# A change to a kernel

A Trainium2 kernel in raw Bass. Each change is traced through the code before it is run; then its result is given, and at the end why.

## The inputs

From the reference program:

~~~python
D_MODEL = 2048
BATCH = 1
SEQ = 256
DEPTH = 1
CHUNK = 64
D_MIX = D_MODEL
D_A = D_MIX // 2
D_B = D_MIX - D_A
GROUP_DIM = 64
N_GROUPS_A = D_A // GROUP_DIM
N_GROUPS_B = D_B // GROUP_DIM
CONV_A_WIDTH = 3
CONV_B_WIDTH = 31
D_IN = 3 * D_A + 2 * D_B
D_FF = 4 * D_MODEL
EPS = 1e-6
DEPTH_2 = 2
N_A_LAYERS = DEPTH_2 // 2
N_B_LAYERS = DEPTH_2 - N_A_LAYERS
RMS_EPS = 1e-6
E_A = D_MODEL
POOL_WINDOWS = (2, 4, 8, 16)
N_POOL_GROUPS = len(POOL_WINDOWS)
POOL_GROUP_DIM = E_A // N_POOL_GROUPS
HEAD_DIM = 128
HEADS_PER_GROUP = D_MODEL // HEAD_DIM
DILATED_PAIRS = ((128, 1), (512, 4), (2048, 16))
N_DIL_GROUPS = len(DILATED_PAIRS)
E_B = HEADS_PER_GROUP * HEAD_DIM
ROPE_THETA = 10000.0
NEG_INF = -1e30
_drawn_inputs = setup_inputs
def setup_inputs(seed=0):
    out = dict(first_inputs(seed))
    for name, value in second_inputs(seed + 1).items():
        if name != "x":
            out[name + "_2"] = value
    return out
def setup_inputs(seed=0):
    import zlib
    import numpy as np
    out = dict(_drawn_inputs(seed))
    spreads = {}
    factors = {'conv_b_bias': 2.733,
     'ln_b_gain': 5.51,
     'ln_b_bias': 6.906,
     'mix_post_gain': 3.548,
     'mlp_pre_gain': 4.074,
     'mlp_post_gain': 4.588,
     'norm_kv_2': 4.753,
     'norm_b_2': 4.571}
    for name, (base, spread) in spreads.items():
        noise = np.random.default_rng([zlib.crc32(name.encode()), seed]).standard_normal(out[name].shape)
        drawn = base * np.exp(spread * noise) if base else spread * noise
        out[name] = __import__('jax').numpy.asarray(drawn.astype(out[name].dtype))
    for name, factor in factors.items():
        out[name] = (out[name] * factor).astype(out[name].dtype)
    return out
~~~

## The kernel

This version passes the check below. Parts that the changes do not touch are left out, as marked.

~~~python
from contextlib import ExitStack
import numpy as np
import concourse.bass as bass
from concourse import mybir
from concourse.alu_op_type import AluOpType as ALU
F32 = mybir.dt.float32
F32R = mybir.dt.float32r
ACT = mybir.ActivationFunctionType
AX_X = mybir.AxisListType.X
P = 128
TOKENS = 256
HALVES = TOKENS // P
D = 2048
KT = D // P
D_A = D // 2
TILES_A = D_A // P
D_FF = 4 * D
# ... lines 18 to 20 left out
ROOT = D ** -0.5
HEADS = D // P
# ... lines 23 to 29 left out
BANK = 512
UNIT = 1024
RAW_SLOTS = 4
SPLIT_SLOTS = 8
NARROW = 256
WIDE = 512
SUPER = 1024
SUPERS = D_FF // SUPER
# ... lines 38 to 44 stand in the diff
CONV_OPS = 3 * TAPS_OUT
CONV_UNITS = 16
TAP_SLOTS = 4
ROW_CONV_B = 0
ROW_CONV_A = ROW_CONV_B + CONV_B
ROW_BIAS_B = ROW_CONV_A + CONV_A
ROW_LN_GAIN = ROW_BIAS_B + 1
# ... lines 52 to 54 left out
class Signal:
    def __init__(self, sem):
        self.sem = sem
        self.count = 0
        self.values = {}
        self.counted = False
    def inc(self, *events, by=1):
        self.count += by
        for event in events:
            self.values[event] = self.count
        return self.sem, by
    def at(self, event):
        return self.sem, self.values[event] if self.counted else 1
# ... lines 68 to 72 left out
class Aside:
    def __init__(self):
        self.left = []
    def add(self, steps):
        self.left.append(steps)
    def begin(self, steps):
        next(steps)
        self.left.append(steps)
    def step(self):
        while self.left:
            try:
                next(self.left[0])
                return
            except StopIteration:
                self.left.pop(0)
    def finish(self):
        while self.left:
            self.step()
def run_all(steps):
    for _ in steps:
        pass
class Job:
    def __init__(self, weight, first_tile, tiles, c0, wide):
# ... lines 96 to 101 left out
        for k in range(first_tile, first_tile + tiles, self.per_unit):
            rows = weight[k * P:(k + self.per_unit) * P, c0:c0 + width]
            self.units.append((rows.rearrange("(k p) n -> p k n", p=P), self.per_unit))
        self.count = len(self.units)
        self.direct = False
        self.id = self.at = self.last = self.pair = self.bank = self.before = self.freed = None
def build(nc, t, out):
    ctx = ExitStack()
    with ctx:
        def sb(name, shape, dt=F32):
            return ctx.enter_context(nc.sbuf_tensor(name, shape, dt))
        signals = []
        def signal(name):
            signals.append(Signal(ctx.enter_context(nc.semaphore(name))))
            return signals[-1]
        raw = sb("raw_weights", [P, RAW_SLOTS, UNIT])
        high = sb("weights_high", [P, SPLIT_SLOTS, UNIT], F32R)
        low = sb("weights_low", [P, SPLIT_SLOTS, UNIT], F32R)
        act_a = sb("act_a", [P, KT, 2, TOKENS], F32R)
        act_b = sb("act_b", [P, KT, 2, TOKENS], F32R)
        resid = sb("resid", [P, HALVES, D])
        wide_rows = sb("wide_rows", [P, HALVES, D])
# ... lines 124 to 133 left out
        sumsq = sb("sumsq", [P, HALVES, 8])
        rstd = sb("rstd", [P, HALVES])
# ... lines 136 to 138 left out
        value = sb("value", [P, 2, BANK])
        banks = ctx.enter_context(nc.psum_tensor("job_banks", [P, 4, BANK], F32))
        aux = ctx.enter_context(nc.psum_tensor("aux_banks", [P, 4, BANK], F32))
        raw_ready = [signal(f"raw_ready{i}") for i in range(RAW_SLOTS)]
# ... lines 143 to 145 left out
        x_ready = [signal(f"x_ready{i}") for i in range(HALVES)]
        row_ready = [signal(f"row_ready{i}") for i in range(2)]
# ... lines 148 to 155 left out
        weights_turned = signal("weights_turned")
        attended = signal("attended")
        high_done = signal("high_done")
        x_high = signal("x_high")
        part_copied = signal("part_copied")
        squared = signal("squared")
        kept = signal("kept")
# ... lines 163 to 168 stand in the diff
        centred_squared = signal("centred_squared")
        deviation = signal("deviation")
        exped = signal("exped")
        weighed = signal("weighed")
        pt_copied = signal("pt_copied")
        low_done = signal("low_done")
        x_low = signal("x_low")
        gathered = signal("gathered")
        taken = signal("taken")
        consts_made = signal("consts_made")
        mean_square = signal("mean_square")
        row_scaled = signal("row_scaled")
# ... lines 181 to 192 left out
        rstd_made = signal("rstd_made")
# ... lines 194 to 198 left out
        def wide_jobs(weight, first_tile=0, tiles=KT):
            return [Job(weight, first_tile, tiles, c, True) for c in range(0, D, WIDE)]
        pairs = D_A // NARROW
        parts_in = [narrow_jobs(w_in, KT, i * D_A, D_A) for i in range(5)]
        mix_b = [j for i in range(pairs) for j in (parts_in[4][i], parts_in[3][i])]
        mix_a = [j for i in range(pairs) for j in (parts_in[1][i], parts_in[2][i], parts_in[0][i])]
        begun = [Job(w_out, 0, TILES_A, c * WIDE, True) for c in range(EARLY)]
# ... lines 206 to 209 left out
        pool_u = narrow_jobs(w_in_a, KT, 0, D)
        pool_gate = narrow_jobs(w_in_a, KT, D, D)
        group_dim = D // N_POOL
# ... lines 213 to 233 left out
        for job in mix_b[2:] + mix_a + group_jobs:
# ... lines 235 to 237 left out
        turns = 0
        for n, job in enumerate(order):
# ... lines 240 to 257 left out
        for job in ended + proj:
            job.freed = [(squared, (job.id, half)) for half in (0, 1)]
        for job in down[0] + vals:
# ... lines 261 to 268 left out
        for i, job in enumerate(group_jobs):
# ... lines 270 to 272 left out
        rows = [scratch[:, 0:D], scratch[:, D:2 * D]]
# ... lines 274 to 306 left out
        def pair_of(job):
            return banks[:, 2 * job.pair:2 * job.pair + 2, :]
# ... lines 309 to 316 left out
        def value_of(job):
            return value[:, job.pair, :].rearrange("p (f n) -> p f n", f=2)
        def parts_of_x(buf, kts, halves):
            toks = slice(halves[0] * P, (halves[-1] + 1) * P)
            return bufs[buf][:, kts, 0, toks], bufs[buf][:, kts, 1, toks]
        BOTH = (0, 1)
        def four(c):
            return slice(4 * c, 4 * c + 4)
        def products_of(k):
            slot = (k - 1) % TAP_SLOTS
            part = value[:, slot, :] if slot < 2 else partial[:, slot - 2, :]
# ... lines 328 to 337 left out
        def sync(e):
            issued = 0
            def loads(upto):
                nonlocal issued
                while issued <= min(upto, total - 1):
                    n, slot = issued, issued % RAW_SLOTS
                    src, k = units[n]
                    dst = raw[:, slot, :].rearrange("p (k n) -> p k n", k=k)
                    if n >= RAW_SLOTS:
                        e.wait_ge(*low_done.at(n - RAW_SLOTS))
                    e.dma_start(dst, src).then_inc(*raw_ready[slot].inc(n, by=16))
                    issued += 1
            def through(job):
                loads(job.last + SPLIT_SLOTS + RAW_SLOTS - 1)
            def load_row(i, name, src):
# ... lines 353 to 362 stand in the diff
                     (staging[ROW_LN_GAIN:ROW_LN_GAIN + 1, :], t["ln_b_gain"]),
                     (staging[ROW_LN_BIAS:ROW_LN_BIAS + 1, :], t["ln_b_bias"]),
                     (staging[ROW_SCALE:ROW_SCALE + 2, :], t["scale_a_2"][0].rearrange("(a n) -> a n", a=2))]
            for dst, src in small:
                e.dma_start(dst, src).then_inc(*vectors_ready.inc("vectors", by=16))
            loads(SPLIT_SLOTS + RAW_SLOTS - 2)
            through(begun[-1])
            e.wait_ge(*x_low.at(("y_a", pairs - 1)))
            e.wait_ge(*x_low.at(("y_b", pairs - 1)))
            load_row(0, "mix_post", t["mix_post_gain"][0])
            load_row(1, "mlp_pre", t["mlp_pre_gain"][0])
# ... lines 374 to 376 left out
            load_row(0, "mlp_post", t["mlp_post_gain"][0])
            e.wait_ge(*row_scaled.at(("up", 1, 3)))
            load_row(1, "norm_a", t["norm_a_2"][0])
            through(up[1][-1])
            for dst, src in ((rope[:, :, :], t["c_rope"]), (masks[:, :, :], t["c_masks"]),
                             (counts[:, :, :], t["c_counts"])):
                e.dma_start(dst, src).then_inc(*const_ready.inc("consts", by=16))
            through(grp[-1][-1])
            e.wait_ge(*x_low.at(("pooled", N_POOL - 1)))
            load_row(0, "norm_kv", t["norm_kv_2"])
            load_row(1, "norm_b", t["norm_b_2"][0])
            through(proj_a[-1])
            for i in range(HALVES):
                e.wait_ge(*squared.at(("x_a", len(proj_a) - 1, i)))
                e.dma_start(resid_dram[:, i, :], resid[:, i, :]).then_inc(*spilled[i].inc("x", by=16))
            through(gates[-2])
            e.wait_ge(*scored.at((HEADS - 1, 1)))
            load_row(0, "norm_f", t["norm_f_2"])
            for i in range(HALVES):
                e.wait_ge(*spilled[i].at("x"))
            e.dma_start(resid[:, :, :], resid_dram).then_inc(*reloaded.inc("x", by=16))
            through(proj_b[-1])
            for half in range(HALVES):
                for c in (2, 0, 3, 1):
                    cols = PIECES[c]
                    e.wait_ge(*(finished if c < 2 else row_scaled).at(("final", half, c)))
                    e.dma_start(out_v[:, half, cols], wide_rows[:, half, cols]).then_inc(*stored.inc("out", by=16))
            e.wait_ge(*stored.at("out"))
        def tensor(e):
# ... lines 406 to 416 left out
            def direct_unit(job, buf, first, u, comes):
# ... lines 418 to 425 left out
                for k in range(job.per_unit):
                    kt = u * job.per_unit + k
                    for h in BOTH:
                        x_there(comes(first + kt, h))
                    xh, xl = x[:, first + kt, 0, :], x[:, first + kt, 1, :]
                    for f in range(2):
                        cols = slice(f * P, (f + 1) * P)
                        e.matmul(o[:, f, :], wh[:, k, cols], xh, start=kt == 0 and f == 0, stop=False)
                        e.matmul(o[:, f, :], wh[:, k, cols], xl, start=False, stop=False)
                        made = e.matmul(o[:, f, :], wl[:, k, cols], xh, start=False,
                                        stop=kt == job.tiles - 1 and f == 1)
                made.then_inc(*unit_used.inc(n))
            def narrow_unit(job, buf, first, u, halves, low_halves, comes):
                n = job.at + u
                s = n % SPLIT_SLOTS
                wh = high[:, s, :].rearrange("p (k n) -> p k n", n=NARROW)
                wl = low[:, s, :].rearrange("p (k n) -> p k n", n=NARROW)
                x = bufs[buf]
                toks = slice(halves[0] * P, (halves[-1] + 1) * P)
                low_toks = slice(low_halves[0] * P, (low_halves[-1] + 1) * P) if low_halves else None
                e.wait_ge(*(low_done.at(n) if low_halves else high_done.at(n)))
                for k in range(job.per_unit):
                    kt = u * job.per_unit + k
                    for h in sorted(set(halves) | set(low_halves)):
                        x_there(comes(first + kt, h))
                    opens = kt == 0 and halves[0] == 0
                    for f in range(2):
                        bank = 2 * job.pair + f
                        if opens:
                            bank_free(job, f)
                        o = banks[:, bank, :].rearrange("p (a n) -> p a n", a=2)
                        if len(halves) == 2:
                            o_both, rhs = banks[:, bank, :], x[:, first + kt, :, :].rearrange("p a n -> p (a n)")
                        else:
                            o_both, rhs = o[:, :, toks], x[:, first + kt, :, toks]
                        made = e.matmul(o_both, wh[:, k, f * P:(f + 1) * P], rhs, start=opens, stop=False)
                    for f in range(2 if low_halves else 0):
                        o = banks[:, 2 * job.pair + f, :].rearrange("p (a n) -> p a n", a=2)
                        made = e.matmul(o[:, 0, low_toks], wl[:, k, f * P:(f + 1) * P], x[:, first + kt, 0, low_toks],
                                        start=False, stop=kt == job.tiles - 1)
                if halves[-1] == 1:
                    made.then_inc(*unit_used.inc(n))
            def narrow(job, buf, comes, first=0):
                for u in range(job.count):
                    if job.direct:
                        direct_unit(job, buf, first, u, comes)
# ... lines 472 to 502 stand in the diff
                soon, last = BEGUN[name]
                first_pass(two, "a", by_four(name), soon)
                next(turns)
                first_pass(two, "a", by_four(name), last)
                run_all(turns)
                second_pass(two, "a", by_four(name), soon + last)
            def wide_unit(job, buf, first, u, half, opens, closes, comes):
                n = job.at + u
                s = n % SPLIT_SLOTS
                wh = high[:, s, :].rearrange("p (k n) -> p k n", n=WIDE)
                wl = low[:, s, :].rearrange("p (k n) -> p k n", n=WIDE)
                o, x = bank_at(2 * job.pair + half), bufs[buf]
                toks = slice(half * P, (half + 1) * P)
# ... lines 516 to 519 left out
                for k in range(job.per_unit):
                    kt = u * job.per_unit + k
                    x_there(comes(first + kt, half))
# ... lines 523 to 527 left out
            def wide(job, buf, comes, first=0, opens=True, closes=True):
                for u in range(job.count):
                    made = wide_unit(job, buf, first, u, 0, opens, closes, comes)
                    if u == job.count - 1:
                        made.then_inc(*unit_used.inc(("half", job.id)))
                    made = wide_unit(job, buf, first, u, 1, opens, closes, comes)
                    made.then_inc(*unit_used.inc(job.at + u))
                    aside.step()
            def wide_by_half(jobs, buf, comes, first, after_first):
                for half in range(HALVES):
                    for job in jobs:
                        for u in range(job.count):
                            made = wide_unit(job, buf, first, u, half, True, True, comes)
                            if half == 1:
                                made.then_inc(*unit_used.inc(job.at + u))
                                aside.step()
                            elif u == job.count - 1:
                                made.then_inc(*unit_used.inc(("half", job.id)))
                    if half == 0:
                        aside.begin(after_first())
            def turned(name, half, pause, each=1, before=None):
                for _ in range(pause):
                    yield
                n = wide_rows[:, half, :]
                for c in range(len(PIECES)):
                    e.wait_ge(*row_scaled.at((name, half, c)))
                    if before is not None:
                        x_there((*before, c))
                    for i in range(WIDE // P):
                        k = c * (WIDE // P) + i
                        made = e.transpose(aux[:, c, i * P:(i + 1) * P], n[:, k * P:(k + 1) * P], ident[:, :])
                    made.then_inc(*rows_turned.inc((name, half, c)))
                    if pause and (c + 1) % each == 0:
# ... lines 561 to 566 stand in the diff
                e.wait_ge(*vectors_ready.at("vectors"))
                x_there(("mix", 1, 3))
                for j in range(TILES_A):
                    made = e.transpose(aux[:, 3, j * ROWS:(j + 1) * ROWS], staging[:, j * P:(j + 1) * P],
                                       ident[0:ROWS, 0:ROWS])
                made.then_inc(*features_turned.inc("features"))
            def mean_of(name, src, bank):
# ... lines 574 to 576 left out
            def layer_norm():
                for _ in range(4):
                    yield
                e.wait_ge(*consts_made.at("ones"))
                mean_of("mean", squares[:, TILES_A - 1, :], 0)
                for _ in range(4):
                    yield
                mean_of("square", squares[:, 0, :], 1)
                yield
# ... lines 586 to 593 stand in the diff
                narrow(mix_b[2 * i + 1], "a", by_four("mix"))
                aside.add(convolve_pauses())
            aside.add(layer_norm())
            for job in mix_a:
                narrow(job, "a", by_four("mix"))
            def mixed_comes(k, h):
                return ("y_a", k // 2) if k < TILES_A else ("y_b", (k - TILES_A) // 2)
            for job in begun:
                if job.pair == 2:
                    x_there(("mix", 1, 2))
                    e.wait_ge(*features_made.at("features"))
                wide(job, "b", mixed_comes, 0, True, False)
            aside.finish()
            for job in ended:
                wide(job, "b", mixed_comes, TILES_A, False, True)
            def add_normed(name, half, pause):
                yield from turned(name, half, pause, 2)
            def first_rows():
# ... lines 612 to 614 left out
                yield from turned("up", 0, 7, 2)
            wide_by_half(proj, "b", mixed_comes, 0, first_rows)
            aside.finish()
            narrow_past_norm(up[0][0:2], "up")
            for job in up[0][2:]:
                narrow(job, "a", by_four("up"))
            def z_comes(s):
                return lambda k, h: ("z", s, (k % Z_TILES) // 2)
            for s in range(1, SUPERS):
                for job in up[s]:
                    narrow(job, "a", by_four("up"))
# ... lines 626 to 630 left out
            wide_by_half(down[s][-2:], "b", z_comes(s), first, lambda: turned("pool", 0, 7, 2, ("up", 1)))
            aside.finish()
            narrow_past_norm(pool_u[0:2], "pool")
            for job in pool_u[2:]:
                narrow(job, "a", by_four("pool"))
# ... lines 636 to 658 left out
            def attend(head):
# ... lines 660 to 687 left out
                cols = slice(head * P, (head + 1) * P)
# ... lines 689 to 718 left out
        def scalar(e):
# ... lines 720 to 722 left out
            def highs(upto):
                nonlocal highs_made
                while highs_made <= min(upto, total - 1):
                    n, r, s = highs_made, highs_made % RAW_SLOTS, highs_made % SPLIT_SLOTS
                    e.wait_ge(*raw_ready[r].at(n))
                    if n >= SPLIT_SLOTS:
                        e.wait_ge(*unit_used.at(n - SPLIT_SLOTS))
                    e.activation(high[:, s, :], raw[:, r, :], ACT.Copy).then_inc(*high_done.inc(n))
                    highs_made += 1
            def freed(n, stepped=False):
                if not stepped:
                    aside.step()
                highs(n + SPLIT_SLOTS)
# ... lines 736 to 738 left out
            def part_there(pair):
                if part_free[pair] is not None:
                    s, event = part_free[pair]
                    e.wait_ge(*s.at(event))
            def part(job):
                e.wait_ge(*unit_used.at(job.last))
                part_there(job.pair)
                e.activation(part_of(job), pair_of(job)[:, :, TOKENS:2 * TOKENS], ACT.Copy).then_inc(
                    *part_copied.inc(job.id))
                part_free[job.pair] = (gathered, (job.id, 0))
            def squares_of(event, half, c, src, junk):
                e.activation(junk, src, ACT.Square, scale=ROOT, accum_out=sumsq[:, half, c:c + 1]).then_inc(*squared.inc(*event))
            def split(event, buf, kts, halves, src, scale=1.0):
                e.activation(parts_of_x(buf, kts, halves)[0], src, ACT.Copy, scale=scale).then_inc(*x_high.inc(event))
            def turned(name, half, buf, pause, each=1, free=None):
                for _ in range(pause):
                    yield
                for c in range(len(PIECES)):
                    e.wait_ge(*rows_turned.at((name, half, c)))
                    if free is not None and c == 0:
                        e.wait_ge(*unit_used.at(free))
                    split((name, half, c), buf, four(c), (half,), aux[:, c, :].rearrange("p (k n) -> p k n", n=P))
                    if pause and (c + 1) % each == 0:
                        yield
# ... lines 763 to 768 stand in the diff
            def squares_of_x(half, pieces):
# ... lines 770 to 783 stand in the diff
                e.wait_ge(*layer_normed.at(("centred", 1)))
                e.activation(squares, conv, ACT.Square).then_inc(*centred_squared.inc("all"))
                yield
                yield
                yield
                yield
                e.wait_ge(*averaged.at("square"))
                e.activation(inv, aux[:, 1, 0:TOKENS], ACT.Sqrt, bias=eps[:, 0:1]).then_inc(*deviation.inc("sqrt"))
                yield
                def split_normed(i):
                    two = slice(2 * i, 2 * i + 2)
                    e.wait_ge(*product.at(("y_b", i)))
                    split(("y_b", i), "b", slice(TILES_A + 2 * i, TILES_A + 2 * i + 2), BOTH, squares[:, two, :], 0.5)
                for i in range(pairs):
                    two = slice(2 * i, 2 * i + 2)
# ... lines 799 to 803 left out
                    e.activation(squares[:, two, :], conv[:, two, :], ACT.Tanh, scale=0.5).then_inc(
# ... lines 805 to 810 left out
            def convolve(i):
                tiles = (2 * i, 2 * i + 1)
                e.wait_ge(*g_made.at(i))
                if i == 0:
                    e.wait_ge(*features_made.at("features"))
# ... lines 816 to 818 left out
                for k in range(1, TAPS_OUT + 1):
# ... lines 820 to 825 left out
                    for f, j in enumerate(tiles):
                        made = e.activation(products_of(k)[:, f, :], gpad[:, j, tap:tap + TOKENS], ACT.Copy,
# ... lines 828 to 849 left out
            for i in range(pairs):
# ... lines 851 to 855 left out
                e.activation(cvpad[:, :, CONV_A - 1:], of_job(c_job), ACT.Copy).then_inc(*kept.inc(("c", i)))
# ... lines 857 to 883 left out
            after = proj[0].at + SPLIT_SLOTS
# ... lines 885 to 906 left out
            def take_down(s, c, half):
                job, dst = down[s][c], wide_rows[:, half, PIECES[c]]
                if s == 0:
                    e.wait_ge(*unit_used.at(("half", job.id) if half == 0 else job.last))
                    e.activation(dst, banks[:, 2 * job.pair + half, :], ACT.Copy).then_inc(*kept.inc((job.id, half)))
# ... lines 912 to 935 left out
            after = down[s][2].at + SPLIT_SLOTS
# ... lines 937 to 954 left out
            for i, job in enumerate(pool_u):
# ... lines 956 to 962 left out
                e.activation(u_buf[:, 2 * j:2 * j + 2, POOL_PAD:], value_of(job), ACT.Copy).then_inc(
# ... lines 964 to 1006 left out
            def keep_vals(c):
                job = vals[c]
                for half in range(HALVES):
# ... lines 1010 to 1012 left out
                    e.activation(wide_rows[:, half, PIECES[c]], banks[:, 2 * job.pair + half, :],
                                 ACT.Copy).then_inc(*kept.inc((job.id, half)))
# ... lines 1015 to 1031 left out
            def attend(head):
# ... lines 1033 to 1040 left out
                for half, own in enumerate(blocks_of):
                    st, w = soft[:, half, :], e3[:, own, 0, :]
                    e.wait_ge(*softened.at(("summed", head, half)))
                    e.activation(w, w, ACT.Copy, scale=st[:, 3:4]).then_inc(*weighed.inc((head, half)))
# ... lines 1045 to 1051 left out
                e.activation(pt_buf, aux[:, 3, 0:3 * P], ACT.Copy).then_inc(*pt_copied.inc(head))
# ... lines 1053 to 1084 left out
            def final_norm(half):
                e.wait_ge(*rstd_made.at(("final", half)))
                for c in range(2):
                    n = wide_rows[:, half, PIECES[c]]
                    e.wait_ge(*product.at(("final", half, c)))
                    e.activation(n, n, ACT.Copy, scale=rstd[:, half:half + 1]).then_inc(
# ... lines 1091 to 1100 left out
        def vector(e):
# ... lines 1102 to 1104 left out
            def lows(upto):
                nonlocal lows_made
                while lows_made <= min(upto, total - 1):
                    n, r, s = lows_made, lows_made % RAW_SLOTS, lows_made % SPLIT_SLOTS
                    e.wait_ge(*high_done.at(n))
                    e.tensor_tensor(low[:, s, :], raw[:, r, :], high[:, s, :].bitcast(F32),
                                    ALU.subtract).then_inc(*low_done.inc(n))
                    lows_made += 1
            def freed(n, stepped=False):
                if not stepped:
                    aside.step()
                lows(n + SPLIT_SLOTS)
# ... lines 1117 to 1119 left out
            def gather(job):
                e.wait_ge(*part_copied.at(job.id))
                if value_free[job.pair] is not None:
                    s, event = value_free[job.pair]
                    e.wait_ge(*s.at(event))
                e.tensor_tensor(value_of(job), pair_of(job)[:, :, 0:TOKENS], part_of(job), ALU.add).then_inc(
                    *gathered.inc((job.id, 0), (job.id, 1)))
            def split(event, buf, kts, halves, src, scale=1.0):
                hi, lo = parts_of_x(buf, kts, halves)
# ... lines 1129 to 1131 left out
                else:
                    e.scalar_tensor_tensor(lo, src, scale, hi.bitcast(F32), ALU.mult, ALU.subtract).then_inc(
                        *x_low.inc(event))
            def mean_squares(name, half, summed):
                e.wait_ge(*squared.at(summed))
                e.wait_ge(*consts_made.at("summand"))
                e.tensor_reduce(sumsq[:, half, 7:8], sumsq[:, half, 0:len(PIECES) + 1], AX_X, ALU.add).then_inc(
                    *mean_square.inc((name, half)))
# ... lines 1140 to 1146 stand in the diff
            def turned(name, half, buf, pause, each=1):
                for _ in range(pause):
                    yield
                for c in range(len(PIECES)):
                    split((name, half, c), buf, four(c), (half,), aux[:, c, :].rearrange("p (k n) -> p k n", n=P))
                    if pause and (c + 1) % each == 0:
# ... lines 1153 to 1174 stand in the diff
                    for f in range(2):
                        j = 2 * i + f
                        if pauses_before(k, f):
                            yield
                        if k == 1:
                            e.wait_ge(*conv_begun.at(j))
                        else:
                            e.wait_ge(*conv_b_done.at(("sum", i, k - 1)))
                        e.scalar_tensor_tensor(conv[:, j, :], gpad[:, j, k:k + TOKENS], column(ROW_CONV_B + k, j),
                                               conv[:, j, :], ALU.mult, ALU.add).then_inc(*conv_b_done.inc((j, k)))
# ... lines 1185 to 1188 left out
                    e.tensor_tensor(conv[:, two, :], conv[:, two, :], products_of(k), ALU.add).then_inc(
                        *conv_b_done.inc(("sum", i, k)))
                yield
            def add_tiles(name, step, dst, a, b):
                e.tensor_tensor(squares[:, dst, :], a, b, ALU.add).then_inc(*layer_normed.inc((step, name)))
                e.wait_ge(*layer_normed.at((step, name)))
            def layer_norm():
                e.wait_ge(*conv_b_done.at(("sum", pairs - 1, TAPS_OUT)))
                add_tiles("mean", "fours", slice(0, 4), conv[:, 0:4, :], conv[:, 4:8, :])
                add_tiles("mean", "twos", slice(4, 6), squares[:, 0:2, :], squares[:, 2:4, :])
                add_tiles("mean", "summed", slice(7, 8), squares[:, 4:5, :], squares[:, 5:6, :])
# ... lines 1200 to 1210 left out
                add_tiles("square", "fours", slice(0, 4), squares[:, 0:4, :], squares[:, 4:8, :])
                add_tiles("square", "twos", slice(0, 2), squares[:, 0:2, :], squares[:, 2:4, :])
                add_tiles("square", "summed", slice(0, 1), squares[:, 0:1, :], squares[:, 1:2, :])
# ... lines 1214 to 1220 left out
                def scale_normed(i):
                    two = slice(2 * i, 2 * i + 2)
                    e.tensor_tensor(conv[:, two, :], conv[:, two, :], inv_twice, ALU.mult).then_inc(
                        *layer_normed.inc(("scaled", i)))
                def gate_normed(i):
                    two = slice(2 * i, 2 * i + 2)
                    e.wait_ge(*squashed.at(("y_b", i)))
                    e.scalar_tensor_tensor(squares[:, two, :], squares[:, two, :], 1.0, conv[:, two, :],
                                           ALU.add, ALU.mult).then_inc(*product.inc(("y_b", i)))
                def split_normed(i):
                    two = slice(2 * i, 2 * i + 2)
# ... lines 1232 to 1240 left out
            for i in range(pairs):
                gate, val = mix_b[2 * i:2 * i + 2]
                units_of(gate)
                if i == 0:
                    e.wait_ge(*features_turned.at("features"))
                    f = aux[:, 3, 0:TILES_A * ROWS].rearrange("p (a b) -> p a b", a=TILES_A)
                    for lo, hi, scale in ((ROW_CONV_B, ROW_CONV_A, 0.5), (ROW_CONV_A, ROW_SCALE, 1.0),
                                          (ROW_SCALE, ROWS, 0.5)):
                        e.tensor_scalar(feature[:, :, lo:hi], f[:, :, lo:hi], scale, None, ALU.mult).then_inc(
                            *features_made.inc("features"))
                    e.wait_ge(*row_scaled.at(("mix", 1, 3)))
# ... lines 1252 to 1263 left out
                e.scalar_tensor_tensor(gpad[:, 2 * i:2 * i + 2, CONV_B - 1:], gate_tanh, 1.0, of_job(val),
                                       ALU.add, ALU.mult).then_inc(*g_made.inc(i))
                aside.add(convolve(i))
            aside.add(layer_norm())
            def convolve_a(i):
                for k in range(1, CONV_A):
                    for f in range(2):
# ... lines 1271 to 1275 left out
                        e.scalar_tensor_tensor(conv3[:, f, :], cvpad[:, f, k:k + TOKENS],
                                               column(ROW_CONV_A + k, j), conv3[:, f, :],
                                               ALU.mult, ALU.add).then_inc(*conv_a_done.inc((j, k)))
            for i in range(pairs):
# ... lines 1280 to 1284 left out
                e.tensor_tensor(cvpad[:, :, CONV_A - 1:], cvpad[:, :, CONV_A - 1:], of_job(v_job),
                                ALU.mult).then_inc(*product.inc(("cv", i)))
# ... lines 1287 to 1293 left out
                e.tensor_tensor(conv3, of_job(b_job), conv3, ALU.mult).then_inc(*product.inc(("y_a", i)))
# ... lines 1295 to 1300 left out
            def take_normed(c, job, half):
                e.wait_ge(*unit_used.at(("half", job.id) if half == 0 else job.last))
                if c == 0 and half == 0:
                    e.wait_ge(*row_ready[0].at("mix_post"))
                    e.wait_ge(*x_high.at(("y_b", pairs - 1)))
                e.tensor_tensor(wide_rows[:, half, PIECES[c]], bank_at(2 * job.pair + half), rows[0][:, PIECES[c]],
                                ALU.mult).then_inc(*taken.inc((job.id, half)))
# ... lines 1308 to 1311 left out
            def add_normed(name, half, summed, meanwhile, last=None):
# ... lines 1313 to 1315 left out
                e.wait_ge(*rstd_made.at(((name, "post"), half)))
                for c, cols in enumerate(PIECES):
                    own = n[:, cols] if last is None or c < 3 else last
                    e.scalar_tensor_tensor(h[:, cols], own, rstd[:, half:half + 1], h[:, cols],
                                           ALU.mult, ALU.add).then_inc(*residual_added.inc((name, half, c)))
# ... lines 1321 to 1330 left out
            after = proj[0].at + SPLIT_SLOTS
# ... lines 1332 to 1344 left out
            def take_up(s, c):
# ... lines 1346 to 1349 left out
                e.scalar_tensor_tensor(v, v, 0.0, v, ALU.max, ALU.mult).then_inc(*product.inc(("z", s, c)))
# ... lines 1351 to 1353 left out
            def add_down(s, c, half):
                job, dst = down[s][c], wide_rows[:, half, PIECES[c]]
                if s > 0:
# ... lines 1357 to 1360 left out
                    e.tensor_tensor(dst, dst, banks[:, 2 * job.pair + half, :], ALU.add).then_inc(
                        *taken.inc((job.id, half)))
            def scale_down(s, c, half):
                dst = wide_rows[:, half, PIECES[c]]
                if s == SUPERS - 1:
                    e.wait_ge(*squared.at(("down", half, c)))
                    e.wait_ge(*row_ready[0].at("mlp_post"))
                    e.tensor_tensor(dst, dst, rows[0][:, PIECES[c]], ALU.mult).then_inc(
# ... lines 1369 to 1391 left out
            after = down[s][2].at + SPLIT_SLOTS
# ... lines 1393 to 1404 left out
            e.tensor_tensor(value[:, 1, :], wide_rows[:, 1, PIECES[3]], rows[0][:, PIECES[3]], ALU.mult).then_inc(
# ... lines 1406 to 1412 left out
            def window_means(g, window):
# ... lines 1414 to 1417 left out
                while shift < window:
                    dst = spare[0]
                    e.tensor_tensor(dst[:, :, POOL_PAD:], src[:, :, POOL_PAD:],
                                    src[:, :, POOL_PAD - shift:POOL_PAD - shift + TOKENS], ALU.add).then_inc(
# ... lines 1422 to 1427 left out
                e.scalar_tensor_tensor(other[:, :, late], src[:, :, late], 1.0 / window, u_buf[:, :, late],
                                       ALU.mult, ALU.subtract).then_inc(*pooled.inc(("late", g)))
                e.wait_ge(*const_ready.at("consts"))
                divisors = counts[:, g, :].unsqueeze(1).to_broadcast([P, tiles_g, POOL_PAD])
                e.tensor_tensor(other[:, :, soon], src[:, :, soon], divisors, ALU.mult).then_inc(
# ... lines 1433 to 1439 left out
            for i, job in enumerate(pool_u):
                if i > 0:
                    units_of(job)
                else:
                    e.wait_ge(*row_scaled.at(("pool", 1, 3)))
# ... lines 1445 to 1454 left out
            for kind, i, job in gates_and_groups:
                units_of(job)
                if kind == "group":
# ... lines 1458 to 1461 left out
                    e.tensor_tensor(y, of_job(job), y, ALU.mult).then_inc(*product.inc(("grp", i)))
# ... lines 1463 to 1470 left out
                e.scalar_tensor_tensor(dst, dst, 1.0, value_of(job), ALU.add, ALU.mult).then_inc(
                    *product.inc(("pool_gate", i)))
                value_free[job.pair] = (product, ("pool_gate", i))
            def take_added(job, c, half):
                h = resid[:, half, PIECES[c]]
                e.wait_ge(*unit_used.at(("half", job.id) if half == 0 else job.last))
                e.tensor_tensor(h, h, banks[:, 2 * job.pair + half, :], ALU.add).then_inc(*taken.inc((job.id, half)))
# ... lines 1478 to 1492 left out
            def rotate(event, job, dst):
                v, part = value_of(job), part_of(job)
                e.wait_ge(*gathered.at((job.id, 0)))
                e.tensor_tensor(part, v, cos, ALU.mult).then_inc(*rotated.inc((event, "cos")))
                e.tensor_tensor(dst[0:mid], v[mid:P], sin[mid:P], ALU.mult).then_inc(*rotated.inc((event, "a")))
                e.tensor_tensor(dst[mid:P], v[0:mid], sin[0:mid], ALU.mult).then_inc(*rotated.inc((event, "b")))
                e.wait_ge(*rotated.at((event, "b")))
                e.tensor_tensor(dst, dst, part, ALU.add).then_inc(*rotated.inc(event))
                value_free[job.pair] = (rotated, event)
            def norm_queries(half, pause):
                h, n = resid[:, half, :], wide_rows[:, half, :]
                e.wait_ge(*rows_turned.at(("keys", half, 3)))
                e.wait_ge(*row_ready[1].at("norm_b"))
                for c, cols in enumerate(PIECES):
                    e.scalar_tensor_tensor(n[:, cols], h[:, cols], rstd[:, half:half + 1], rows[1][:, cols],
                                           ALU.mult, ALU.mult).then_inc(*row_scaled.inc(("queries", half, c)))
# ... lines 1509 to 1518 left out
            e.wait_ge(*row_scaled.at(("queries", 1, 3)))
# ... lines 1520 to 1524 left out
            def attend(head):
# ... lines 1526 to 1528 left out
                for half, own in enumerate(blocks_of):
# ... lines 1530 to 1533 left out
                    e.scalar_tensor_tensor(e_buf[:, own, :], ps, SCORE_SCALE, mask, ALU.mult, ALU.add).then_inc(
# ... lines 1535 to 1539 left out
                    e.tensor_scalar(st[:, 1:2], st[:, 0:1], -1.0, None, ALU.mult).then_inc(
                        *softened.inc(("negated", head, half)))
                for half, own in enumerate(blocks_of):
# ... lines 1543 to 1545 left out
                    for g in range(1, GROUPS):
                        if g > 1:
                            e.wait_ge(*softened.at(("summing", head, half)))
                        e.tensor_tensor(w, w, e3[:, own, g, :], ALU.add).then_inc(
# ... lines 1550 to 1569 left out
            for i, job in enumerate(gates):
# ... lines 1571 to 1578 left out
                e.scalar_tensor_tensor(v, part, 1.0, v, ALU.add, ALU.mult).then_inc(*product.inc(("silu", i)))
                e.wait_ge(*product.at(("silu", i)))
                e.wait_ge(*x_low.at(("head", 2 * i + 1)))
                e.tensor_tensor(part, act_a[:, k, 0, :].bitcast(F32), act_a[:, k, 1, :].bitcast(F32),
                                ALU.add).then_inc(*product.inc(("whole", i)))
                e.wait_ge(*product.at(("whole", i)))
                e.tensor_tensor(v, v, part, ALU.mult).then_inc(*product.inc(("gate", i)))
# ... lines 1586 to 1590 left out
            def take_gained(c, half):
                cols = PIECES[c]
                take_added(proj_b[c], c, half)
                e.wait_ge(*taken.at((proj_b[c].id, half)))
                e.tensor_tensor(wide_rows[:, half, cols], resid[:, half, cols], rows[0][:, cols], ALU.mult).then_inc(
                    *product.inc(("final", half, c)))
            def final_norm(half):
                mean_squares("final", half, ("x_b", 3, half))
                e.wait_ge(*rstd_made.at(("final", half)))
                for c in (2, 3):
                    n = wide_rows[:, half, PIECES[c]]
                    e.wait_ge(*product.at(("final", half, c)))
                    e.tensor_scalar(n, n, rstd[:, half:half + 1], None, ALU.mult).then_inc(
                        *row_scaled.inc(("final", half, c)))
            e.wait_ge(*reloaded.at("x"))
            e.wait_ge(*row_ready[0].at("norm_f"))
# ... lines 1607 to 1616 left out
        def gpsimd(e):
            e.memset(minus_half[:, :], -0.5).then_inc(*half_made.inc("half"))
            e.wait_ge(*half_made.at("half"))
            for name, half in (("mix", 0), ("mix", 1), (("up", "post"), 0), ("up", 0), (("up", "post"), 1), ("up", 1),
                               (("pool", "post"), 0), ("pool", 0), (("pool", "post"), 1), ("pool", 1),
                               ("keys", 0), ("keys", 1), ("final", 0), ("final", 1)):
                e.wait_ge(*mean_square.at((name, half)))
                e.tensor_tensor(rstd[:, half:half + 1], sumsq[:, half, 7:8], minus_half[:, 0:1], ALU.pow).then_inc(
# ... lines 1625 to 1672 left out
~~~

## The check

Each version is built for the chip and then run in the instruction-level simulator with its race detector on. The run must end, and the outputs must be finite and agree with the reference within bounds. A version can fail by a data race, a semaphore race, a deadlock, NaN or inf, wrong values, a read of memory that it has not written, or a refusal by the build. The simulator fills memory that was never written with NaN and refuses most reads of bytes that still belong to an earlier tile.

## Change 1, to the kernel above

~~~diff
--- before.py
+++ after.py
@@ -38,7 +38,7 @@
 Z_TILES = SUPER // P
 PIECES = [slice(c, c + WIDE) for c in range(0, D, WIDE)]
 EARLY = 3
-LATE = 1
+MIX_BEGUN = (0, 1, 2, 3, 4)
 BEGUN = {"up": ((0, 4, 1, 2, 3), (5,)), "pool": ((0, 4, 1, 2, 3), ())}
 MASKED = -1e30
 TAPS_OUT = 15
@@ -163,6 +163,9 @@
         conv_begun = signal("conv_begun")
         tapped = signal("tapped")
         normed = signal("normed")
+        gain_ready = signal("gain_ready")
+        gain_spread = signal("gain_spread")
+        gain_kept = signal("gain_kept")
         finished = signal("finished")
         squashed = signal("squashed")
         gate_scaled = signal("gate_scaled")
@@ -353,10 +356,9 @@
                 e.dma_start(rows[i], src.partition_broadcast(P)).then_inc(*row_ready[i].inc(name, by=16))
             x_in = t["x"][0].rearrange("(h p) n -> p h n", p=P)
             e.dma_start(resid[:, 0, :], x_in[:, 0, :]).then_inc(*x_ready[0].inc("x", by=16))
-            load_row(0, "mix_pre", t["mix_pre_gain"][0])
-            loads(RAW_SLOTS - 1)
+            loads(RAW_SLOTS - 2)
             e.dma_start(resid[:, 1, :], x_in[:, 1, :]).then_inc(*x_ready[1].inc("x", by=16))
-            loads(SPLIT_SLOTS - 1)
+            loads(SPLIT_SLOTS - 3)
             small = [(staging[ROW_CONV_B:ROW_CONV_B + CONV_B, :], t["conv_b_w"][0]),
                      (staging[ROW_CONV_A:ROW_CONV_A + CONV_A, :], t["conv_a_w"][0]),
                      (staging[ROW_BIAS_B:ROW_BIAS_B + 1, :], t["conv_b_bias"]),
@@ -472,31 +474,19 @@
                     else:
                         narrow_unit(job, buf, first, u, BOTH, BOTH, comes)
                     aside.step()
-            def narrow_by_half(two, buf, comes, between, after=None):
-                def low_later(job, u):
-                    return job is two[1] or u >= job.count - LATE
-                for job in two:
-                    for u in range(job.count):
-                        narrow_unit(job, buf, 0, u, (0,), () if low_later(job, u) else (0,), comes)
-                        aside.step()
-                between()
-                for job in two:
-                    for u in range(job.count):
-                        narrow_unit(job, buf, 0, u, (1,), BOTH if low_later(job, u) else (1,), comes)
-                        aside.step()
-                    if after is not None and job is two[0]:
-                        after()
             def first_pass(two, buf, comes, order):
                 for i in order:
                     job, u = two[i // two[0].count], i % two[0].count
                     narrow_unit(job, buf, 0, u, (0,), (), comes)
                     aside.step()
-            def second_pass(two, buf, comes, begun):
+            def second_pass(two, buf, comes, begun, after=None):
                 for j, job in enumerate(two):
                     for u in range(job.count):
                         halves = (1,) if j * job.count + u in begun else BOTH
                         narrow_unit(job, buf, 0, u, halves, BOTH, comes)
                         aside.step()
+                    if after is not None and job is two[0]:
+                        after()
             def narrow_past_norm(two, name):
                 turns = turned(name, 1, 1, 2, (name, 0))
                 next(turns)
@@ -561,6 +551,11 @@
                         yield
             def by_four(name):
                 return lambda k, h: (name, h, k // 4)
+            e.wait_ge(*gain_ready.at("mix_pre"))
+            e.wait_ge(*consts_made.at("unit"))
+            for c, cols in enumerate(PIECES):
+                e.matmul(banks[:, c, :], value[0:1, 0, 0:P], rows[0][0:1, cols], start=True, stop=True).then_inc(
+                    *gain_spread.inc(c))
             e.wait_ge(*ident_ready.at("ident"))
             run_all(turned("mix", 0, 1))
             def features():
@@ -586,8 +581,14 @@
                 yield
                 for _ in range(pairs):
                     yield
-            aside.begin(turned("mix", 1, 7, 4, ("mix", 0)))
-            narrow_by_half(mix_b[0:2], "a", by_four("mix"), aside.finish, features)
+            turns = turned("mix", 1, 1, 2, ("mix", 0))
+            next(turns)
+            e.wait_ge(*gain_kept.at(3))
+            first_pass(mix_b[0:2], "a", by_four("mix"), MIX_BEGUN[:-1])
+            next(turns)
+            first_pass(mix_b[0:2], "a", by_four("mix"), MIX_BEGUN[-1:])
+            run_all(turns)
+            second_pass(mix_b[0:2], "a", by_four("mix"), MIX_BEGUN, features)
             aside.add(convolve_pauses())
             for i in range(1, pairs):
                 narrow(mix_b[2 * i], "a", by_four("mix"))
@@ -763,6 +764,7 @@
             def turned_piece(name, half, c):
                 e.wait_ge(*rows_turned.at((name, half, c)))
                 split((name, half, c), "a", four(c), (half,), aux[:, c, :].rearrange("p (k n) -> p k n", n=P))
+            e.dma_start(rows[0][0:1, :], t["mix_pre_gain"]).then_inc(*gain_ready.inc("mix_pre", by=16))
             e.dma_start(ident[:, :], t["c_ident"]).then_inc(*ident_ready.inc("ident", by=16))
             e.wait_ge(*consts_made.at("ones"))
             e.activation(rstd[:, 0:1], mean_ones[:, 0:1], ACT.Tanh).then_inc(*squashed.inc("table"))
@@ -770,14 +772,24 @@
                 e.wait_ge(*x_ready[half].at("x"))
                 for c, cols in tuple(enumerate(PIECES))[pieces]:
                     squares_of([("mix", half, c)], half, c, resid[:, half, cols], wide_rows[:, half, cols])
+            def keep_gain(c):
+                e.wait_ge(*gain_spread.at(c))
+                e.activation(rows[0][:, PIECES[c]], banks[:, c, :], ACT.Copy).then_inc(*gain_kept.inc(c))
+            keep_gain(0)
             squares_of_x(0, slice(0, 2))
+            keep_gain(1)
+            keep_gain(2)
             highs(0)
+            keep_gain(3)
             for n, _ in enumerate(turned("mix", 0, "a", 1)):
-                if n > 0:
-                    highs(min(n, RAW_SLOTS - 1))
-            squares_of_x(1, slice(0, 4))
+                if 0 < n < len(PIECES):
+                    highs(n - 1)
+            squares_of_x(1, slice(0, 3))
+            highs(RAW_SLOTS)
+            for n, _ in enumerate(turned("mix", 1, "a", 1)):
+                if n == 3:
+                    highs(RAW_SLOTS + 1)
             highs(SPLIT_SLOTS - 1)
-            run_all(turned("mix", 1, "a", 0))
             def layer_norm():
                 for _ in range(4):
                     yield
@@ -1140,7 +1152,8 @@
             def scale_rows(name, half, row, gain):
                 h, n = resid[:, half, :], wide_rows[:, half, :]
                 e.wait_ge(*rstd_made.at((name, half)))
-                e.wait_ge(*row_ready[row].at(gain))
+                if gain is not None:
+                    e.wait_ge(*row_ready[row].at(gain))
                 for c, cols in enumerate(PIECES):
                     e.scalar_tensor_tensor(n[:, cols], h[:, cols], rstd[:, half:half + 1], rows[row][:, cols],
                                            ALU.mult, ALU.mult).then_inc(*row_scaled.inc((name, half, c)))
@@ -1153,22 +1166,33 @@
                         yield
             e.memset(eps[:, :], EPS).then_inc(*consts_made.inc("eps"))
             e.memset(sumsq[:, :, len(PIECES):len(PIECES) + 1], EPS).then_inc(*consts_made.inc("summand"))
+            e.memset(value[0:1, 0, 0:P], 1.0).then_inc(*consts_made.inc("unit"))
             e.memset(mean_ones[:, :], 1.0 / D_A).then_inc(*consts_made.inc("ones"))
             e.wait_ge(*squashed.at("table"))
-            e.wait_ge(*x_ready[0].at("x"))
-            for c in (2, 3):
-                x = resid[:, 0, PIECES[c]]
-                e.tensor_tensor_reduce(wide_rows[:, 0, PIECES[c]], x, x, 1.0 / D, 0.0, ALU.mult, ALU.add,
-                                       sumsq[:, 0, c:c + 1]).then_inc(*mean_square.inc(("mix", 0, c)))
-            e.wait_ge(*mean_square.at(("mix", 0, 3)))
+            def squares_of_x(half, pieces):
+                e.wait_ge(*x_ready[half].at("x"))
+                for c in pieces:
+                    x = resid[:, half, PIECES[c]]
+                    e.tensor_tensor_reduce(wide_rows[:, half, PIECES[c]], x, x, 1.0 / D, 0.0, ALU.mult, ALU.add,
+                                           sumsq[:, half, c:c + 1]).then_inc(*mean_square.inc(("mix", half, c)))
+                e.wait_ge(*mean_square.at(("mix", half, pieces[-1])))
+            squares_of_x(0, (2, 3))
             mean_squares("mix", 0, ("mix", 0, 1))
-            scale_rows("mix", 0, 0, "mix_pre")
+            e.wait_ge(*rstd_made.at(("mix", 0)))
+            for c, cols in enumerate(PIECES):
+                e.wait_ge(*gain_kept.at(c))
+                e.scalar_tensor_tensor(wide_rows[:, 0, cols], resid[:, 0, cols], rstd[:, 0:1], rows[0][:, cols],
+                                       ALU.mult, ALU.mult).then_inc(*row_scaled.inc(("mix", 0, c)))
             for n, _ in enumerate(turned("mix", 0, "a", 1)):
-                lows(min(n, RAW_SLOTS - 1))
-            mean_squares("mix", 1, ("mix", 1, 3))
-            scale_rows("mix", 1, 0, "mix_pre")
-            lows(RAW_SLOTS)
-            run_all(turned("mix", 1, "a", 0))
+                if n in (1, 2):
+                    lows(n - 1)
+            squares_of_x(1, (3,))
+            mean_squares("mix", 1, ("mix", 1, 2))
+            e.wait_ge(*gain_kept.at(3))
+            scale_rows("mix", 1, 0, None)
+            for n, _ in enumerate(turned("mix", 1, "a", 1)):
+                if n == 2:
+                    lows(2)
             def convolve(i):
                 two = slice(2 * i, 2 * i + 2)
                 for k in range(1, TAPS_OUT + 1):
~~~

### Trace

1. The diff, hunk by hunk.
- Constants: `LATE` goes; `MIX_BEGUN = (0, 1, 2, 3, 4)` comes.
- Semaphores: `gain_ready`, `gain_spread`, `gain_kept` are added.
- Sync: `load_row(0, "mix_pre", ...)` goes; `loads` goes to 2, then to 5.
- Tensor helpers: `narrow_by_half` goes; `second_pass` takes `after`.
- Tensor start: four K=1 matmuls spread the gain row into `banks[:, 0..3, :]`.
- Tensor mix: a first pass of units 0-3, transposes, unit 4, transposes, second pass.
- Scalar: a DMA of one gain row, `keep_gain`, new places for `highs`, three squares of half 1.
- Vector `scale_rows`: `gain` may be None.
- Vector start: a memset of `value[0:1, 0, 0:P]`, squares of piece 3 of half 1, a split-up scaling, fewer `lows`.

2. Who writes the bytes of the spread? `value[0:1, 0, 0:P]` is memset to 1.0 by Vector, with `consts_made` "unit" as the third increment of eps, summand, unit, ones. Tensor waits for "unit". `rows[0][0:1, :]` is filled by the DMA on the scalar queue, 16 on `gain_ready`, and Tensor waits for it. The operands are [1,128] and [1,512] in fp32, start at partition 0, and the output is [128,512] fp32, exactly one 2 KiB bank. Every partition receives 1.0 times the gain. Written before read on both operands.

3. Does `keep_gain(c)` overwrite what a matmul still reads? It writes `rows[0][:, PIECES[c]]`, partition 0 included. It first waits `gain_spread.at(c)`, carried by matmul c itself; matmuls c+1 onwards read other columns. ACT reads bank c while PE writes bank c+1 or later, so no bank is shared at one time. The DMA into row 0 precedes by way of `gain_ready`. This suspicion closes.

4. Can mix work overwrite banks before the gain is copied? Pair 0 is banks 0 and 1, pair 1 is banks 2 and 3. Tensor has `e.wait_ge(*gain_kept.at(3))` before `first_pass`; ScalarE is strict FIFO and 3 is its fourth copy. The gain matmuls left bits set in all 512 columns. Units 0 and 4 are the `kt == 0` units and go with `halves=(0,)`, so `opens` is true and `start` clears the whole bank, as the Trainium skill's PSUM page states. Half 1 columns then find clear bits and overwrite at their first write.

5. The passes by hand. Each job has 16 tiles, 4 per unit, so 4 units; indices 0-3 are job 0, 4-7 job 1. First pass: 0,1,2,3, later 4, highs only, half 0. Second pass: indices 0-4 use `(1,)` with lows `BOTH`; 5, 6, 7 use `BOTH`, `BOTH`. No second-pass unit opens: unit 0 and unit 4 have `halves[0] == 1`. Every low product of both halves is added once, and `unit_used` is raised once per unit, in order 0..7. Sums are complete.

6. Is the start a cycle? Vector does its memsets before waiting for `squashed` "table". Scalar issues the two DMAs, waits "ones" (now 4), does the table activation, then waits for `gain_spread` 0. Tensor needs only the row and "unit". Scalar needs nothing from Vector beyond that. No cycle there.

7. Raw, high and low, with numbers. Sync issues 0,1,2, x half 1, 3, then 4 after `low_done` of 0 and 5 after that of 1, then the small vectors. Scalar makes high 0 before `keep_gain(3)`. Its `turned("mix", 0)` yields n=0..4, so highs 0, 1, 2 by n=1, 2, 3. Vector makes low 0 at n=1 and low 1 at n=2. So raw 4 and 5 arrive. Scalar then squares three pieces of half 1 and makes highs 3 and 4. Tensor's first pass needs highs 0-3, then unit 4 needs high 4; both are made before Scalar waits for `rows_turned` of half 1. High 5 comes at n=3 of that loop, after piece 2.

8. Do highs 6 and 7 hang? Raw 6 needs `low_done` 2 and raw 7 needs `low_done` 3. Low 2 is made at n=2 of Vector's half 1 loop; high 2 exists by then. Low 3 has no printed call before the mix loop: the removed `lows(RAW_SLOTS)` made it. The next printed call is `units_of(gate)`, whose body is left out; `freed(0)` gives `lows(8)`, starting with low 3, whose high is already done. Scalar finishes all half 1 splits before `highs(SPLIT_SLOTS - 1)`, so Vector is not held from reaching it. Then low 3 frees raw 7, lows 4-7 follow, and high 8 needs `unit_used` 0, which Tensor raises with low 0 only. Unit 3 needs low 3, made in the same loop. It moves on.

9. `features` runs after job 0 of the second pass. It waits "vectors", issued after raw 5, with no wait past low 1, and `("mix", 1, 3)`. Vector waits `features_turned` after the gate's units, which lie before `features` in Tensor's order. The callback keeps its old place.

10. The squares. Scalar writes junk into `wide_rows[:, 1, pieces 0..2]` and `sumsq` columns 0..2; Vector writes piece 3 and column 3 and waits for its own `mean_square`. `mean_squares("mix", 1, ("mix", 1, 2))` waits for the last of Scalar's three. Column 4 is the eps summand. All five columns are present. `mean_square` counts (0,2),(0,3),(0),(1,3),(1) = 1..5, all from Vector; GpSimd waits 3 then 5, so an early increment cannot stand in for either.

11. Scaling. Half 0 waits `rstd_made` and `gain_kept.at(c)` per piece before reading `rows[0]`. Half 1 waits `gain_kept.at(3)` and, inside `scale_rows`, rstd. Other callers still pass a gain name in the printed lines. `mix_post` overwrites `rows[0]` only after the last `x_low` of y_a and y_b, far behind both scalings.

12. Are half 1 transposes safe on aux banks 0-3? `before=("mix", 0)` makes Tensor call `x_there(("mix", 0, c))` before writing bank c; its body is left out, but the same argument form served the earlier version. Vector's later write of `value` by `gather` waits `part_copied`, which follows `unit_used`, behind the gain matmuls.

13. Weighing. No operand is illegal, no new read lacks its writer, and the `low_done` chain advances. The riskiest new access is the reuse of `banks` 0-3 and `rows[0]` for the gain, closed by `e.wait_ge(*gain_kept.at(3))` and `e.wait_ge(*gain_spread.at(c))`. What stays uncertain is the unprinted body of `units_of`. The forecast is a pass.

Verdict before the run: it passes the check (chance of passing: 83 in 100).

### Result

The version passed the check. It also gave the right result on a Trainium2 chip.

## Why change 1 passed

A near version failed with a data race:

~~~text
PsumBankConflict: PSUM bank conflict (core 0): DVE READ(job_banks) and the earlier Activation READ(job_banks) both use PSUM bank 1, partitions 0-31, and nothing orders them: the earlier instruction is Activation instruction #7 and engine DVE is only synchronized with Activation instructions through #6.
Prior Instruction I-1500 : ACT Activation wait:S[gain_spread]>=2 out=[dt.float32@scratch_set+512:[[4224, 128], [1, 512]]] in=[dt.float32@job_banks_set+512:[[2048, 128], [1, 512]], 0, 1, 0] func=ActivationFunctionType.Copy  update:S[gain_kept]++1
[cut]
~~~

From that version to this one:

~~~diff
--- before.py
+++ after.py
@@ -1181,6 +1181,6 @@
             e.wait_ge(*rstd_made.at(("mix", 0)))
             for c, cols in enumerate(PIECES):
-                e.wait_ge(*gain_spread.at(c))
-                e.scalar_tensor_tensor(wide_rows[:, 0, cols], resid[:, 0, cols], rstd[:, 0:1], banks[:, c, :],
+                e.wait_ge(*gain_kept.at(c))
+                e.scalar_tensor_tensor(wide_rows[:, 0, cols], resid[:, 0, cols], rstd[:, 0:1], rows[0][:, cols],
                                        ALU.mult, ALU.mult).then_inc(*row_scaled.inc(("mix", 0, c)))
             for n, _ in enumerate(turned("mix", 0, "a", 1)):
~~~

The easiest place to break is the overlap of ScalarE's gain copies with VectorE's scaling of half 0. ScalarE's `keep_gain(c)` reads `banks[:, c, :]` and writes `rows[0][:, PIECES[c]]`. VectorE waits `gain_kept.at(c)` and then reads the gain only from `rows[0][:, cols]`, so it gets completed bytes and never touches `banks` for the gain.

The near version waited `gain_spread.at(c)` and read `banks[:, c, :]`. That wait orders VectorE after the matmul, but not against ScalarE's copy of the same bank. The message shows the copy with `gain_spread>=2` and bank 1, which is `keep_gain(1)`, against a DVE read of `job_banks`, with DVE synchronized only through Activation #6. In the code, `rstd_made` follows `mean_squares`, which waits for the square of piece 1. That square stands directly before `keep_gain(1)`, so it is likely #6. Piece 0 was thus already ordered and piece 1 was not.

The deciding rule comes from both the message and the Trainium skill's PSUM page: two engines must be ordered on one bank and quadrant, reads against reads included. The page reports errors and wrong data on trn2; the near version on a chip is not run.

`banks` is safe for mix work because Tensor waits `gain_kept.at(3)` before `first_pass`.

The trace in hindsight. The forecast was right. Step 11 decided it: half 0 waits `gain_kept.at(c)` per piece before reading `rows[0]`. It did not say that this also keeps VectorE off the banks ScalarE is copying, and step 3 compared ScalarE only with TensorE. Steps 4 and 3 cover the bank reuse and the partition 0 overwrite. Step 8 is false in one clause: low 3 was made before by the removed `lows(min(n, RAW_SLOTS - 1))` at n=3, and the removed `lows(RAW_SLOTS)` made low 4. Its conclusion does not rest on that. Step 11 says that other callers of `scale_rows` pass a gain name in the printed lines, but no other call is printed after the change.

Step 8 rested on the unprinted `units_of`, and step 12 on the unprinted `x_there` and on what the earlier version did. The pass settles that the run does not hang in the simulator, and the chip result shows a right result there.

To carry over. When a staged PSUM value is copied out by ScalarE and also used by VectorE, check that VectorE is ordered after the copy, not just after the matmul, before it reads the copied bytes, and that the two engines' reads of one bank and quadrant are ordered one way or the other, since two unordered reads of one bank also conflict.
